# A change to a kernel

A Trainium2 kernel in Tile for eight cores. Each change is traced through the code before it is run; then its result is given, and at the end why.

## The inputs

From the reference program:

~~~python
D_MODEL = 1024
BATCH = 1
SEQ = 1024
DEPTH = 2
N_META = 16
BLOCK = 128
MLA_HEADS = 4
Q_LORA = 256
KV_LORA = 256
QK_NOPE = 128
QK_ROPE = 64
QK_HEAD = QK_NOPE + QK_ROPE
V_HEAD = 128
MLA_WIDTH = MLA_HEADS * V_HEAD
RET_HEADS = 4
RET_HEAD = 128
RET_WIDTH = RET_HEADS * RET_HEAD
MIX_WIDTH = MLA_WIDTH + RET_WIDTH
IN_SIZES = (Q_LORA, KV_LORA, QK_ROPE, RET_WIDTH, RET_WIDTH, RET_WIDTH, RET_WIDTH)
N_IN = sum(IN_SIZES)
D_FF = -(-(8 * D_MODEL) // (3 * 256)) * 256
ROPE_BASE = 10000.0
EPS = 1e-6
NEG_INF = -1e30
kernel_name = "hybrid_mla_retention_swiglu"
_drawn_inputs = setup_float32
def setup_float32(seed: int = 0) -> dict:
    key = jax.random.key(0)
    ks = jax.random.split(key, 20)
    def w(k, shape, fan_in):
        return jax.random.normal(k, shape, jnp.float32) * fan_in ** -0.5
    def gain(k, shape):
        return 1.0 + 0.02 * jax.random.normal(k, shape, jnp.float32)
    return {
        "x": jax.random.normal(ks[0], (BATCH, SEQ, D_MODEL), jnp.float32),
        "meta_tokens": jax.random.normal(ks[1], (N_META, D_MODEL), jnp.float32),
        "attn_norm_g": gain(ks[2], (DEPTH, D_MODEL)),
        "w_in": w(ks[3], (DEPTH, D_MODEL, N_IN), D_MODEL),
        "q_a_norm_g": gain(ks[4], (DEPTH, Q_LORA)),
        "w_q_b": w(ks[5], (DEPTH, Q_LORA, MLA_HEADS * QK_HEAD), Q_LORA),
        "kv_a_norm_g": gain(ks[6], (DEPTH, KV_LORA)),
        "w_kv_b": w(ks[7], (DEPTH, KV_LORA, MLA_HEADS * (QK_NOPE + V_HEAD)), KV_LORA),
        "q_norm_g": gain(ks[8], (DEPTH, QK_HEAD)),
        "k_norm_g": gain(ks[9], (DEPTH, QK_HEAD)),
        "mla_out_norm_g": gain(ks[10], (DEPTH, MLA_WIDTH)),
        "ret_norm_g": gain(ks[11], (DEPTH, RET_WIDTH)),
        "ret_norm_b": 0.02 * jax.random.normal(ks[12], (DEPTH, RET_WIDTH), jnp.float32),
        "w_out": w(ks[13], (DEPTH, MIX_WIDTH, D_MODEL), MIX_WIDTH),
        "ffn_norm_g": gain(ks[14], (DEPTH, D_MODEL)),
        "w_gate_up": w(ks[15], (DEPTH, D_MODEL, 2 * D_FF), D_MODEL),
        "w_down": w(ks[16], (DEPTH, D_FF, D_MODEL), D_FF),
    }
def setup_float32(seed=0):
    import zlib
    import numpy as np
    out = dict(_drawn_inputs(seed))
    spreads = {}
    factors = {'q_a_norm_g': 4.605,
     'q_norm_g': 4.995,
     'k_norm_g': 4.458,
     'mla_out_norm_g': 3.331,
     'ret_norm_g': 6.061,
     'ret_norm_b': 5.621,
     'ffn_norm_g': 3.393}
    for name, (base, spread) in spreads.items():
        noise = np.random.default_rng([zlib.crc32(name.encode()), seed]).standard_normal(out[name].shape)
        drawn = base * np.exp(spread * noise) if base else spread * noise
        out[name] = __import__('jax').numpy.asarray(drawn.astype(out[name].dtype))
    for name, factor in factors.items():
        out[name] = (out[name] * factor).astype(out[name].dtype)
    return out
def setup_inputs():
    return {k: jnp.asarray(v).astype(jnp.bfloat16) for k, v in setup_float32(0).items()}
~~~

## The kernel

This version passes the check below. Parts that the changes do not touch are left out, as marked.

~~~python
import ml_dtypes
import numpy as np
import concourse.bass as bass
import concourse.tile as tile
from concourse import mybir
from concourse.replica_groups import get_hbm_peer
F32 = mybir.dt.float32
BF = mybir.dt.bfloat16
FH = mybir.dt.float16
ACT = mybir.ActivationFunctionType
ALU = mybir.AluOpType
AX = mybir.AxisListType
ALL = ("core_a", "core_b", "hbm")
GROUPS = [list(range(8))]
T = 130
EPS = 1e-6
NEG = -1e30
def input_shard_spec():
    return {"x": (None, ALL, None), "meta_tokens": (ALL, None)}
def host_tables():
    gam = 1.0 - 2.0 ** (-5.0 - np.arange(4, dtype=np.float64))
    lg = np.log(gam)
    idx = np.arange(128, dtype=np.float64)
    ks = 128.0 ** -0.5
    t = {}
    rope = np.zeros((8, 128, 4, T), np.float32)
    mask = np.zeros((8, 128, 1024), np.float32)
    coef = np.zeros((8, 128, 40), np.float32)
    mmask = np.full((8, 128, 64), NEG, np.float32)
    mdec = np.zeros((8, 128, 64), np.float32)
    def ang(dim, pos):
        inv = (10000.0 ** (-np.arange(0, dim, 2, dtype=np.float32) / np.float32(dim))).astype(np.float32)
        return (pos.astype(np.float32)[:, None] * inv[None, :]).astype(np.float32)
    for c in range(8):
# ... lines 35 to 37 left out
        rope[c, :, 0] = np.tile(np.cos(am).T, (4, 1))
        rope[c, :, 1] = np.tile(np.sin(am).T, (4, 1))
        rope[c, :, 2] = np.tile(np.cos(ar).T, (2, 1))
        rope[c, :, 3] = np.tile(np.sin(ar).T, (2, 1))
# ... lines 42 to 48 left out
        for h in range(4):
            for i in range(2):
                n = 2 * c + i
                mmask[c, h * 32 + 2:h * 32 + 32] = 0.0
                for k in range(n + 1):
                    mmask[c, h * 32 + i, h * 16 + k] = 0.0
                    mdec[c, h * 32 + i, h * 16 + k] = np.exp((n - 15) * lg[h])
    t["rope"] = rope.reshape(8 * 128, 4 * T)
    t["mask"] = mask.reshape(8 * 128, 1024).astype(ml_dtypes.bfloat16)
    zeta = np.stack([np.exp((127 - idx) * lg[h]) * ks for h in range(4)], 1)
# ... lines 59 to 67 left out
    def rot(D, n):
        m = np.zeros((128, 128))
        for b in range(n):
            for i in range(D // 2):
                m[b * D + i, b * D + i + D // 2] = -1.0
                m[b * D + i + D // 2, b * D + i] = 1.0
        return m
# ... lines 75 to 88 left out
def kernel(tc, ins, outs):
    nc = tc.nc
    V, S, G, P, SY = nc.vector, nc.scalar, nc.gpsimd, nc.tensor, nc.sync
# ... lines 92 to 96 left out
    with ExitStack() as st:
# ... lines 98 to 101 left out
        def mm(shape=(128, 512), dt=F32, n=None):
            return pp.tile(list(shape), dt, name="mm", tag="mm", bufs=8)
        SH = {"kh16": ("x16", 2), "rv16": ("x16", 2), "qh16": ("x16", 2), "rk_": ("rn", 1), "rqn": ("rn", 1), "sqn": ("sqn", 1),
              "sqn2": ("sqn", 1), "xt": ("b2k", 2), "mt": ("b2k", 2), "sq": ("b2k", 2), "om": ("b2k", 2), "hT": ("hg", 1), "identf": ("tt", 1), "onm": ("onm", 1), "on": ("on", 4),
              "sS0": ("aa", 1), "sS1": ("hg", 1)}
        def act(name, shape, dt, bufs=1):
            tag, bufs = SH.get(name, (name, bufs))
            return ap_.tile(list(shape), dt, name=name, tag=tag, bufs=bufs)
        def bc(ap, shape):
            return ap.to_broadcast(list(shape))
        st.enter_context(tc.manual_schedule(engines={mybir.EngineType.PE, mybir.EngineType.Activation, mybir.EngineType.DVE, mybir.EngineType.SP, mybir.EngineType.Pool}))
        ones = cp.tile([128, 768], BF, name="ones")
# ... lines 114 to 116 left out
        dum = cp.tile([128, 512], BF, name="dum")
        V.memset(dum[:], 0.0)
        epsc = cp.tile([128, 2], F32, name="epsc")
        V.memset(epsc[:, 0:1], EPS)
        V.memset(epsc[:, 1:2], 192 * EPS)
        def warm(n):
            pw = mm([128, 512])
            for i in range(n):
                P.matmul(pw[:], dum[:, 0:128], dum[:], start=True, stop=True)
        ga1 = cp.tile([16, 128], BF, name="ga1")
# ... lines 127 to 130 left out
        rope = cp.tile([128, 4, T], F32, name="rope")
        G.dma_start(out=rope[:].rearrange("p a t -> p (a t)"), in_=tabs["rope"][bass.ds(pid * 128, 128), :])
        ga2 = cp.tile([12, 256], BF, name="ga2")
        V.memset(ga2[:], 0.0)
        gb = cp.tile([40, 128], BF, name="gb")
# ... lines 136 to 138 left out
        mats = cp.tile([128, 640], FH, name="mats")
        S.dma_start(out=mats[:], in_=tabs["mats"][:, :])
        pc = cp.tile([128, 172], F32, name="pc")
        G.dma_start(out=pc[:], in_=tabs["percore"][bass.ds(pid * 128, 128), :])
        mask = cp.tile([128, 1024], BF, name="mask")
        G.dma_start(out=mask[:], in_=tabs["mask"][bass.ds(pid * 128, 128), :])
        S.dma_start(out=ga2[4:8, 0:128], in_=ins["q_a_norm_g"].rearrange("l (k p) -> (l k) p", p=128))
        S.dma_start(out=ga2[10:12, 0:192], in_=ins["q_norm_g"][:, :])
        cst = cp.tile([128, 1536], FH, name="cst")
# ... lines 148 to 161 left out
        qrz = cp.tile([128, 4, T], FH, name="qrz")
        V.memset(qrz[:], 0.0)
        pmz2 = cp.tile([128, 2, 128], FH, name="pmz2")
        V.memset(pmz2[:], 0.0)
        qmz = cp.tile([128, 3, 4, 32], FH, name="qmz")
        V.memset(qmz[:], 0.0)
        sz = cp.tile([128, 2, 128], FH, name="sz")
        V.memset(sz[:], 0.0)
        mallv = cp.tile([128, 512], FH, name="mallv")
        G.memset(mallv[:], 0.0)
        diag = cp.tile([128, 32, 128], FH, name="diag")
        def gains(nm, g_, n, w_=1):
            gf = cp.tile([128, w_, n], F32, name=nm + "f")
            pg = mm([128, w_, n], BF)
            for i in range(w_):
                P.transpose(pg[:, i], g_[:, 128 * i:128 * i + 128], identb[0:n, 0:n])
            V.tensor_copy(out=gf[:], in_=pg[:])
            return gf[:].rearrange("p w n -> p (w n)")
        for c in range(8):
            G.tensor_tensor(diag[:, 4 * c:4 * c + 4, :], bc(mats[:, 0:128].unsqueeze(1), [128, 4, 128]),
                            bc(pc[:, 4 * c:4 * c + 4].unsqueeze(2), [128, 4, 128]), op=ALU.mult)
        h = cp.tile([128, 8, T], F32, name="h")
        warm(5)
# ... lines 185 to 190 left out
        V.tensor_copy(out=h[:, 0:4, 0:128], in_=pst[0][:])
        S.copy(h[:, 4:8, 0:128], pst[1][:])
        V.tensor_copy(out=h[:, :, 128:130], in_=psm[:])
        GN = gains("ga1", ga1, 16)
        def ring(name, shape, tag="ring", bufs=7):
            return wp.tile(list(shape), BF, name=name, tag=tag, bufs=bufs)
        queue = []
        def wdma(out, in_, after=None):
            d = SY.dma_start(out=out, in_=in_)
            queue.append(d)
            if after is not None:
                tc.add_manual_dep(d.ins, after.ins.name, mybir.DependencyInfo(mybir.DependencyClass.Sync, mybir.DependencyReason.DATA),
                                  reason="behind the exchange")
            if len(queue) > 3:
                tc.add_manual_dep(d.ins, queue[-4].ins.name, mybir.DependencyInfo(mybir.DependencyClass.Sync, mybir.DependencyReason.DATA),
                                  reason="bounded queue")
        def wload(l):
            w = {"late": [], "later": []}
            win = ins["w_in"][l].rearrange("(k p) n -> p k n", p=128)
            wa = wp.tile([128, 8, 576], BF, name="wa", tag="wa", bufs=1)
            wdma(wa[:, :, 256:576], win[:, :, 256:576])
            wkv = wp.tile([128, 2, 1024], BF, name="wkv", tag="wkv", bufs=1)
            wdma(wkv[:], ins["w_kv_b"][l].rearrange("(k p) n -> p k n", p=128))
            wdma(wa[:, :, 0:256], win[:, :, 0:256])
            wq = wp.tile([128, 2, 768], BF, name="wq", tag="wq", bufs=1)
            w["a"], w["kv"], w["q"] = wa, wkv, wq
            for i, nm in ((1, "rk"), (2, "rv"), (0, "rq"), (3, "rg")):
                t = ring("w" + nm, [128, 8, 512])
                w[nm] = t
                def rload(k, after=None, t=t, i=i):
                    wdma(t[:, k:k + 4], win[:, k:k + 4, 576 + 512 * i:1088 + 512 * i], after)
                if l == 0 and nm != "rk":
                    w["late"] += [lambda after=None, f=rload: f(0, after), lambda after=None, f=rload: f(4, after)]
                    if nm == "rq":
                        w["late"].append(lambda after=None: wdma(cst[:], tabs["cst"][:, :]))
                else:
                    rload(0)
                    rload(4)
# ... lines 229 to 234 left out
            for i in range(2):
# ... lines 236 to 238 left out
                for k in (0, 2):
                    f = lambda after=None, t=t, k=k, kk=kk: wdma(t[:, k:k + 2], wo[:, kk + k:kk + k + 2, :], after)
                    if l == 0:
                        w["later"].append(f)
                    else:
                        f()
            return w
        def fload(l, w, after):
            tags = {"g5": ("kt", 1), "g6": ("vu", 2), "g7": ("vu", 2), "d4": ("kt", 1)}
            wg = ins["w_gate_up"][l].rearrange("(k p) n -> p k n", p=128)
            if l == 0:
                tags = {"g5": ("kt", 1), "d1": ("vu", 2), "d2": ("vu", 2)}
                for i in range(6):
                    n = 256 if i < 5 else 128
                    t = ring("wg%d" % i, [128, 8, 512], *tags.get("g%d" % i, ("ring", 7)))
                    wdma(t[:, :, 0:n], wg[:, :, bass.ds(half + 256 * i, n)], after if i == 0 else None)
                    wdma(t[:, :, 256:256 + n], wg[:, :, bass.ds(half + (2816 + 256 * i), n)])
                    w["g%d" % i] = t
                for i in range(3):
                    t = ring("wd%d" % i, [128, 4, 1024], *tags.get("d%d" % i, ("ring", 7)))
                    for k in range(0, 4 if i < 2 else 3, 2):
                        n = 2 if i < 2 or k == 0 else 1
                        wdma(t[:, k:k + n, :], ins["w_down"][l, bass.ds(half + 128 * (4 * i + k), 128 * n), :].rearrange("(k p) n -> p k n", p=128))
                    w["d%d" % i] = t
                return
            for i in range(11):
                t = ring("wg%d" % i, [128, 8, 512], *tags.get("g%d" % i, ("ring", 7)))
                wdma(t[:, :, 0:256], wg[:, :, 256 * i:256 * i + 256], after if i == 0 else None)
                wdma(t[:, :, 256:512], wg[:, :, 2816 + 256 * i:2816 + 256 * i + 256])
                w["g%d" % i] = t
            wd = ins["w_down"][l].rearrange("(k p) n -> p k n", p=128)
            for i in range(6):
                n = 4 if i < 5 else 2
                if l == 1:
                    t = ring("wd%d" % i, [128, 16, 256], *tags.get("d%d" % i, ("ring", 7)))
# ... lines 274 to 283 left out
        def powm(o, i, eps):
            S.activation(o, i, ACT.Ln, bias=epsc[:, 0:1] if eps == EPS else epsc[:, 1:2])
            S.activation(o, o, ACT.Exp, scale=-0.5)
        GRP = ((0, 3), (3, 3), (6, 2))
        class Norm:
            def __init__(self, gain, TT):
                self.gain, self.TT = gain, TT
                self.hg = act("hg", [128, 8, T], F32)
                self.sq = act("sq", [128, 8, T], BF)
                self.ps = None
            def feed(self, a, n):
                S.activation(self.sq[:, a:a + n, 0:self.TT], h[:, a:a + n, 0:self.TT], ACT.Square)
            def sums(self, a, n):
                if self.ps is None:
                    self.ps = mm([128, T])
                for k in range(a, a + n):
                    P.matmul(self.ps[:, 0:self.TT], o1024, self.sq[:, k, 0:self.TT], start=k == 0, stop=k == 7)
            def scale(self, a, n, eng):
                eng.tensor_tensor(self.hg[:, a:a + n, 0:self.TT], h[:, a:a + n, 0:self.TT],
                                bc(self.gain[:, a:a + n].unsqueeze(2), [128, n, self.TT]), op=ALU.mult)
            def finish(self):
                TT = self.TT
                warm(4)
                hn = act("hn", [128, 8, T], FH)
                rs = act("rs", [128, T], F32)
                powm(rs[:, 0:TT], self.ps[:, 0:TT], EPS)
                for a in range(0, 6, 2):
                    V.tensor_tensor(hn[:, a:a + 2, 0:TT], self.hg[:, a:a + 2, 0:TT],
                                    bc(rs[:, 0:TT].unsqueeze(1), [128, 2, TT]), op=ALU.mult)
                for k in (6, 7):
                    V.scalar_tensor_tensor(hn[:, k, 0:TT], h[:, k, 0:TT], self.gain[:, k:k + 1], rs[:, 0:TT], op0=ALU.mult, op1=ALU.mult)
                return hn
        def lin(ps, w, c0, n, src, t0, t1):
            for k in range(8):
                P.matmul(ps, w[:, k, c0:c0 + n], src[:, k, t0:t1], start=k == 0, stop=k == 7)
        na = Norm(GN[:, 0:8], T)
        w = wload(0)
# ... lines 321 to 326 left out
        for l in range(2):
            first = l == 0
            TQ = T if first else 128
            hn = na.finish()
            KT = wp.tile([128, 2, 8, 3, T], FH, name="KT", tag="kt", bufs=1)
            VA = wp.tile([128, 8, 512], FH, name="VA", tag="vu", bufs=2)
            UA = wp.tile([128, 8, 528], FH, name="UA", tag="vu", bufs=2)
            ko, qo = off["k_norm_g"], off["q_norm_g"]
            go, bo = off["ret_norm_g"] + 4 * l, off["ret_norm_b"] + 4 * l
            def two(t, j, TT):
                if isinstance(t, list):
                    return t[j][:, :, 0:TT]
                return t[:, j, 0:2 * T].rearrange("p (a t) -> p a t", a=2)[:, :, 0:TT]
            def linear(w_, nm_, TT, js, pb):
                for j in js:
                    for i in range(2):
                        lin(two(pb, j, TT)[:, i], w_[nm_], 256 * j + 128 * i, 128, hn, 0, TT)
# ... lines 344 to 371 left out
            if first:
                V.tensor_copy(out=ga2[:, 192:256], in_=ga2[:, 128:192])
                GA = gains("ga2", ga2, 12, 2)
# ... lines 375 to 389 left out
            for i in range(2):
                V.tensor_tensor(kr[:, i, :], prd[:, i, :], rope[:, i, :], op=ALU.mult)
            V.tensor_tensor(krr[:], kr[:, 0, :], kr[:, 1, :], op=ALU.add)
            prk = [mm([128, 2, T])]
            if first:
                warm(2)
            else:
                linear(w, "rk", T, (0,), prk)
            pss2 = mm([128, T])
# ... lines 399 to 419 left out
            def q_sum():
                for j in range(2):
                    psq = mm([128, 2, T])
                    for i in range(2):
                        P.matmul(psq[:, i, 0:TQ], o1, sqn2[:, 2 * j + i, 0:TQ], start=True, stop=False)
                        P.matmul(psq[:, i, 0:TQ], opar[i], sqr[:, j, 0:TQ], start=False, stop=True)
                    powm(rqn[:, 2 * j:2 * j + 2, 0:TQ], psq[:, :, 0:TQ], 192 * EPS)
            def q_rope():
                prt = mm([128, 2, T])
                for j in range(2):
                    P.matmul(prt[:, j, 0:TQ], r64T, qr16[:, j, 0:TQ], start=True, stop=True)
                t1 = act("t1", [128, 2, T], F32, bufs=2)
                t2 = act("t2", [128, 2, T], F32, bufs=2)
                V.tensor_tensor(t1[:, :, 0:TQ], qr16[:, :, 0:TQ], bc(rope[:, 0:1, 0:TQ], [128, 2, TQ]), op=ALU.mult)
                V.tensor_tensor(t2[:, :, 0:TQ], prt[:, :, 0:TQ], bc(rope[:, 1:2, 0:TQ], [128, 2, TQ]), op=ALU.mult)
                V.tensor_tensor(t1[:, :, 0:TQ], t1[:, :, 0:TQ], t2[:, :, 0:TQ], op=ALU.add)
                return t1
            def q_norm(j, t1):
                V.scalar_tensor_tensor(qn[:, 2 * j:2 * j + 2, 0:TQ], two(pq, j, TQ), GA[:, qo + l:qo + l + 1],
                                       rqn[:, 2 * j:2 * j + 2, 0:TQ], op0=ALU.mult, op1=ALU.mult)
                for p_ in range(2):
                    sl = slice(64 * p_, 64 * p_ + 64)
                    V.tensor_tensor(qrz[sl, 2 * j + p_, 0:TQ], t1[sl, j, 0:TQ], rqn[sl, 2 * j + p_, 0:TQ], op=ALU.mult)
            pk = [mm([128, 2, T]), mm([128, 2, T])]
            for j in range(2):
# ... lines 445 to 453 left out
            for j in range(2):
# ... lines 455 to 461 left out
                for p_ in range(2):
                    sl = slice(64 * p_, 64 * p_ + 64)
                    klast = V.tensor_tensor(ksend[sl, j, 2, :], krr[sl, :], rk_[sl, 2 * j + p_, :], op=ALU.mult)
            if first:
                q_lin()
                warm(2)
                qt = q_rope()
                warm(2)
            S.copy(vsend[:], pv[:])
            pvm = mm([2, 512])
            for k in range(2):
                P.matmul(pvm[:], ckn[:, k, 128:130], wv[:, k, :, 128:256], start=k == 0, stop=k == 1)
            S.copy(mvsend[:], pvm[:])
            with tc.collective(replica_groups=GROUPS, shared_outs=[KT[:], VA[:], mallv[:]], sems=4, stream="kv") as cc:
                inc = []
                for j in range(2):
                    inc.append(cc.remote_dma_broadcast_einops(KT[:, j].rearrange("p r a t -> p r (a t)"),
                                                              ksend[:, j].rearrange("p a t -> p (a t)"),
                                                              remote_sem=cc.sems[j], repeat="R p f -> S p R f"))
                i3 = cc.remote_dma_broadcast_einops(mallv[0:16, :], mvsend[:], remote_sem=cc.sems[3], repeat="R p f -> S (R p) f")
                inc.append(cc.remote_dma_broadcast_einops(VA[:], vsend[:], remote_sem=cc.sems[2], repeat="R p f -> S p R f"))
                for j in range(2):
                    cc.wait_inc(cc.sems[j], inc[j], acquire=[KT[:, j]])
                cc.wait_inc(cc.sems[3], i3, acquire=[mallv[:]])
                cc.wait_inc(cc.sems[2], inc[2], acquire=[VA[:]])
            for i, f in enumerate(w["late"]):
                f(klast if i == 1 else None)
            def rk_lin(j):
                if j or first:
                    while len(prk) <= j:
                        prk.append(mm([128, 2, T]))
                    linear(w, "rk", T, (j,), prk)
            def rk_copy(j):
                S.copy(kh16[:, 2 * j:2 * j + 2, :], two(prk, j, T))
            def rot(src, j, TT):
                pr = mm([128, 2, T])
                for i in range(2):
                    P.matmul(pr[:, i, 0:TT], r128T, src[:, 2 * j + i, 0:TT], start=True, stop=True)
                return pr
            def rk_rope(j):
                pr = rot(kh16, j, T)
                t1 = act("t1", [128, 2, T], F32, bufs=2)
                t2 = act("t2", [128, 2, T], F32, bufs=2)
                V.tensor_tensor(t1[:], two(prk, j, T), bc(rope[:, 2:3, :], [128, 2, T]), op=ALU.mult)
                V.tensor_tensor(t2[:], pr[:], bc(rope[:, 3:4, :], [128, 2, T]), op=ALU.mult)
                V.tensor_tensor(kh[:, 2 * j:2 * j + 2, :], t1[:], t2[:], op=ALU.add)
            def rv_lin(j):
                pv_ = mm([128, 2, T])
                for i in range(2):
                    lin(pv_[:, i], w["rv"], 256 * j + 128 * i, 128, hn, 0, T)
                S.copy(rv16[:, 2 * j:2 * j + 2, :], pv_[:])
            usend = act("usend", [128, 528], FH)
            kz = act("kz", [128, 4, 128], FH)
            rv = act("rv", [128, 4, 128], FH)
            def u_k():
                pkt = mm([128, 4, 128], FH)
                for i in range(4):
                    P.transpose(pkt[:, i, :], kh[:, i, 0:128], ident)
                V.tensor_tensor(kz[:], pkt[:], bc(zeta.unsqueeze(2), [128, 4, 128]), op=ALU.mult)
            def u_v():
                pv2 = mm([128, 4, 128], FH)
                for i in range(4):
                    P.transpose(pv2[:, i, :], rv16[:, i, 0:128], ident)
                S.copy(rv[:], pv2[:])
                G.tensor_tensor(usend[:, 512:520].rearrange("p (h t) -> p h t", h=4), kh[:, :, 128:130],
                                mzeta.rearrange("p (h t) -> p h t", h=4), op=ALU.mult)
                G.tensor_copy(out=usend[:, 520:528].rearrange("p (h t) -> p h t", h=4), in_=rv16[:, :, 128:130])
            def u_send():
                pu = mm([128, 4, 128])
                for i in range(4):
                    P.matmul(pu[:, i, :], kz[:, i, :], rv[:, i, :], start=True, stop=True)
                ucp = S.copy(usend[:, 0:512], pu[:].rearrange("p a f -> p (a f)"))
                with tc.collective(replica_groups=GROUPS, shared_outs=[UA[:]], sems=1, stream="u") as cc:
                    i2 = cc.remote_dma_broadcast_einops(UA[:], usend[:], remote_sem=cc.sems[0], repeat="R p f -> S p R f")
                    cc.wait_inc(cc.sems[0], i2, acquire=[UA[:]])
                for i, f in enumerate(w["later"]):
                    f(ucp if i == 0 else None)
                fload(l, w, None if first else ucp)
            qh16 = act("qh16", [128, 4, T], FH)
            qx = act("qx", [128, 4, 128], FH)
            sg = act("sg", [128, 4, T], F32)
            sgb = act("sgb", [128, 4, T], F32)
            srt = act("srt", [128, 4, 128], FH)
            def rq_lin(j):
                ps = mm([128, 2, T])
                for i in range(2):
                    lin(ps[:, i, 0:TQ], w["rq"], 256 * j + 128 * i, 128, hn, 0, TQ)
                S.copy(qh16[:, 2 * j:2 * j + 2, 0:TQ], ps[:, :, 0:TQ])
            def rq_rot(j):
                pr = rot(qh16, j, TQ)
                t1 = act("t1", [128, 2, T], F32, bufs=2)
                t2 = act("t2", [128, 2, T], F32, bufs=2)
                (V if first else G).tensor_tensor(t1[:, :, 0:TQ], qh16[:, 2 * j:2 * j + 2, 0:TQ], bc(rope[:, 2:3, 0:TQ], [128, 2, TQ]), op=ALU.mult)
                V.tensor_tensor(t2[:, :, 0:TQ], pr[:, :, 0:TQ], bc(rope[:, 3:4, 0:TQ], [128, 2, TQ]), op=ALU.mult)
                V.tensor_tensor(qh[:, 2 * j:2 * j + 2, 0:TQ], t1[:, :, 0:TQ], t2[:, :, 0:TQ], op=ALU.add)
                G.tensor_tensor(qx[:, 2 * j:2 * j + 2], qh[:, 2 * j:2 * j + 2, 0:128], xi.rearrange("p (h t) -> p h t", h=4)[:, 2 * j:2 * j + 2],
                                op=ALU.mult)
            def rg_lin(j):
                ps = mm([128, 2, T])
                for i in range(2):
                    lin(ps[:, i, 0:TQ], w["rg"], 256 * j + 128 * i, 128, hn, 0, TQ)
                return lambda: V.tensor_scalar(sg[:, 2 * j:2 * j + 2, 0:TQ], ps[:, :, 0:TQ], -40.0, None, op0=ALU.max)
            def silu_gate(j):
                th = act("th", [128, 2, T], F32, bufs=2)
                sj = sg[:, 2 * j:2 * j + 2, 0:TQ]
                S.activation(th[:, :, 0:TQ], sj, ACT.Exp, scale=-1.0)
                S.activation(th[:, :, 0:TQ], th[:, :, 0:TQ], ACT.Ln, bias=1.0)
                S.activation(th[:, :, 0:TQ], th[:, :, 0:TQ], ACT.Exp, scale=-1.0)
                G.tensor_tensor(sj, th[:, :, 0:TQ], sj, op=ALU.mult)
                G.tensor_tensor(sgb[:, 2 * j:2 * j + 2, 0:TQ], sj, bc(GB[:, bo + 2 * j:bo + 2 * j + 2].unsqueeze(2), [128, 2, TQ]), op=ALU.mult)
                G.tensor_tensor(sj, sj, bc(GB[:, go + 2 * j:go + 2 * j + 2].unsqueeze(2), [128, 2, TQ]), op=ALU.mult)
            def inner():
                psr = mm([128, 4, 128])
                for i in range(4):
                    P.matmul(psr[:, i, :], kh[:, i, 0:128], qh[:, i, 0:128], start=True, stop=True)
                V.tensor_tensor(srt[:], psr[:], dec.rearrange("p (h t) -> p h t", h=4), op=ALU.mult)
            sc = float(192.0 ** 0.5)
            mo = off["mla_out_norm_g"] + 4 * l
            mx = act("mx", [128, 4], F32)
            smm = act("smm", [128, 4, 16], F32)
            nb = act("nb", [128, 4], F32)
            ssum = act("ssum", [128, 8], F32)
            oss = act("oss", [128, 8], F32)
            y = act("y", [128, 8, T], FH)
            hd = {}
            def metascores(j):
                psm_ = mm([128, 2, 16])
                for i in range(2):
                    hh = 2 * j + i
                    P.matmul(psm_[:, i, :], qn[:, hh, 0:128], KT[:, j, :, i, 128:130], start=True, stop=False)
                    P.matmul(psm_[:, i, :], qrz[:, hh, 0:128], KT[:, j, :, 2, 128:130], start=False, stop=True)
                V.tensor_reduce(mx[:, 2 * j:2 * j + 2], psm_[:], axis=AX.X, op=ALU.max)
                S.copy(smm[:, 2 * j:2 * j + 2], psm_[:])
            def scores(hh):
                mh = act("mh", [128, 2], F32, bufs=2)
                sS = act("sS%d" % (hh % 2), [128, 1024], F32)
                for a in range(2):
                    pS = mm([128, 512])
                    P.matmul(pS[:], qn[:, hh, 0:128], KT[:, hh // 2, 4 * a:4 * a + 4, hh % 2, 0:128], start=True, stop=False)
                    P.matmul(pS[:], qrz[:, hh, 0:128], KT[:, hh // 2, 4 * a:4 * a + 4, 2, 0:128], start=False, stop=True)
                    V.tensor_tensor_reduce(out=sS[:, 512 * a:512 * a + 512], in0=pS[:], in1=mask[:, 512 * a:512 * a + 512], scale=1.0,
                                           scalar=mx[:, hh:hh + 1], op0=ALU.add, op1=ALU.max, accum_out=mh[:, a:a + 1])
                V.tensor_scalar(nb[:, hh:hh + 1], mh[:, 1:2], mh[:, 0:1], -sc, op0=ALU.max, op1=ALU.mult)
                hd["S", hh] = sS
            def probs(hh):
                pr_ = act("pr_", [128, 1024], FH, bufs=2)
                S.activation(pr_[:], hd["S", hh][:], ACT.Exp, bias=nb[:, hh:hh + 1], scale=sc, accum_out=ssum[:, hh:hh + 1])
                S.activation(pmz2[:, hh % 2, 0:16], smm[:, hh, :], ACT.Exp, bias=nb[:, hh:hh + 1], scale=sc, accum_out=ssum[:, 4 + hh:5 + hh])
                s_ = ssum[:, hh:hh + 1]
                hd["P", hh] = pr_
            def turn(hh):
                pT = mm([128, 8, 128], FH)
                for i in range(8):
                    P.transpose(pT[:, i, :], hd["P", hh][:, 128 * i:128 * i + 128], ident)
                pX = mm([128, 128], FH)
                P.transpose(pX[:], pmz2[:, hh % 2, :], ident)
                pt = act("pt", [128, 8, 128], FH, bufs=2)
                V.tensor_copy(out=pt[:], in_=pT[:])
                ptm = act("ptm", [128, 128], FH, bufs=2)
                V.tensor_copy(out=ptm[:], in_=pX[:])
                hd["T", hh] = (pt, ptm)
            def values(hh):
                pt, ptm = hd["T", hh]
                hd["O", hh] = mm([128, 128])
                po = hd["O", hh][:]
                P.matmul(po, ptm[:], mallv[:, 128 * hh:128 * hh + 128], start=True, stop=False)
                for i in range(8):
                    P.matmul(po, pt[:, i, :], VA[:, i, 128 * hh:128 * hh + 128], start=False, stop=i == 7)
            def rms_rows(po_, l2, ss, nm):
                junk = act("osq", [128, 128], BF)
                S.activation(junk[:], po_, ACT.Square, scale=128.0 ** -0.5, accum_out=ss)
                S.activation(ss, ss, ACT.Ln, bias=l2)
                S.activation(ss, ss, ACT.Exp, scale=-0.5)
                o = act(nm, [128, 128], FH, bufs=2)
                S.activation(o[:], po_, ACT.Copy, scale=ss)
                return o
            def on_a(hh):
                s_ = ssum[:, hh:hh + 1]
                V.tensor_tensor(s_, s_, ssum[:, 4 + hh:5 + hh], op=ALU.add)
                V.tensor_scalar(oss[:, 4 + hh:5 + hh], s_, s_, EPS, op0=ALU.mult, op1=ALU.mult)
                hd["N", hh] = rms_rows(hd["O", hh][:], oss[:, 4 + hh:5 + hh], oss[:, hh:hh + 1], "on")
            def yout(hh):
                pY = mm([128, 128], FH)
                P.transpose(pY[:], hd["N", hh][:], ident)
                S.activation(y[:, hh, 0:128], pY[:], ACT.Copy, scale=GB[:, mo + hh:mo + hh + 1])
            def stack(src, nm, n=128):
                ps = mm([128, 128])
                for hh in range(4):
                    P.matmul(ps[:], reph[0:n, 128 * hh:128 * hh + 128], src[0:n, 128 * hh:128 * hh + 128], start=hh == 0, stop=hh == 3)
                b = act(nm, [128, 128], FH)
                V.tensor_copy(out=b[:], in_=ps[:])
                return b
            def gnorm(po_, nh, nm):
# ... lines 655 to 661 left out
                def done():
                    V.scalar_tensor_tensor(mv[:, 0:nh, 0], mv[:, 0:nh, 0], -1.0, mv[:, 0:nh, 1], op0=ALU.mult, op1=ALU.mult)
                    o = act(nm, [128, 4, 128], FH)
                    for i in range(nh):
                        if i % 2 == 0:
                            V.tensor_scalar(o[:, i, :], po_[:, i, :], mv[:, i, 1:2], mv[:, i, 0:1], op0=ALU.mult, op1=ALU.add)
                        else:
                            S.activation(o[:, i, :], po_[:, i, :], ACT.Identity, scale=mv[:, i, 1:2], bias=mv[:, i, 0:1])
                    return o
                return done
            def metatok():
                um = act("um", [128, 2, 4, 16], FH)
                for i in range(2):
                    G.tensor_copy(out=um[:, i].rearrange("p h (r t) -> p h r t", r=8),
                                  in_=UA[:, :, 512 + 8 * i:520 + 8 * i].rearrange("p r (h t) -> p h r t", h=4))
                hd["um"] = um
            def metaturn():
                um = hd["um"]
                pmt = mm([16, 8, 128], FH)
                for i in range(8):
                    P.transpose(pmt[:, i, :], um[:, i // 4, i % 4, :], ident)
                return pmt
            def metacopy(pmt):
                kvm = act("kvm", [16, 8, 128], FH)
                V.tensor_copy(out=kvm[:], in_=pmt[:])
                hd["kvm"] = kvm
            def metastate():
                kvm = hd["kvm"]
                pu0 = mm([128, 4, 128])
                for i in range(4):
                    P.matmul(pu0[:, i, :], kvm[:, i, :], kvm[:, 4 + i, :], start=True, stop=True)
                u0 = act("u0", [128, 4, 128], FH)
                S.copy(u0[:], pu0[:])
                return u0
            def state_a(i0, i1):
                if i0 == 0:
                    hd["st"] = mm([128, 4, 128])
                for i in range(i0, i1):
                    for c in range(7):
                        P.matmul(hd["st"][:, i, :], diag[:, 4 * c + 4 + i, :], UA[:, c, 128 * i:128 * i + 128], start=i == 0 and c == 0, stop=False)
            def state_b(u0):
                for i in range(4):
                    P.matmul(hd["st"][:, i, :], diag[:, i, :], u0[:, i, :], start=False, stop=i == 3)
                sst = act("sst", [128, 4, 128], FH)
                S.copy(sst[:, 0:2], hd["st"][:, 0:2])
                V.tensor_copy(out=sst[:, 2:4], in_=hd["st"][:, 2:4])
                return sst
            def cross(sst):
                por = mm([128, 4, 128])
                for i in range(4):
                    P.matmul(por[:, i, :], srt[:, i, :], rv[:, i, :], start=True, stop=False)
                    P.matmul(por[:, i, :], qx[:, i, :], sst[:, i, :], start=False, stop=True)
                return gnorm(por, 4, "orn")
            def yret(orn):
                prT = mm([128, 4, 128], FH)
                tt = act("tt", [128, 4, 128], F32)
                for i in range(4):
                    P.transpose(prT[:, i, :], orn[:, i, :], ident)
                V.tensor_tensor(tt[:], prT[:], sg[:, :, 0:128], op=ALU.mult)
                V.tensor_tensor(y[:, 4:8, 0:128], tt[:], sgb[:, :, 0:128], op=ALU.add)
            def mq_q():
                for i, src in enumerate((qn, qrz)):
                    G.tensor_copy(out=qmz[:, i, :, 0:2], in_=src[:, :, 128:130])
            def mq_scores():
                qm = [qmz[:, i].rearrange("p h i -> p (h i)") for i in range(2)]
                pm_ = mm([128, 4, 16])
                for hh in range(4):
                    P.matmul(pm_[:, hh, :], qm[0], KT[:, hh // 2, :, hh % 2, 128:130], start=True, stop=False)
                    P.matmul(pm_[:, hh, :], qm[1], KT[:, hh // 2, :, 2, 128:130], start=False, stop=True)
                smq = act("smq", [128, 64], F32)
                mq = act("mq", [128, 2], F32)
                V.tensor_tensor(smq[:], pm_[:].rearrange("p h k -> p (h k)"), mmask, op=ALU.add)
                V.tensor_reduce(mq[:, 0:1], smq[:], axis=AX.X, op=ALU.max)
                V.tensor_scalar(mq[:, 1:2], mq[:, 0:1], -sc, None, op0=ALU.mult)
                sume = act("sume", [128, 3], F32)
                S.activation(sz[:, 0, 0:64], smq[:], ACT.Exp, bias=mq[:, 1:2], scale=sc, accum_out=sume[:, 0:1])
                V.tensor_scalar(sume[:, 1:2], sume[:, 0:1], sume[:, 0:1], EPS, op0=ALU.mult, op1=ALU.mult)
                hd["sume"] = sume
            def mq_mla():
                vst = stack(mallv, "vst")
                pzt = mm([128, 128], FH)
                P.transpose(pzt[:], sz[:, 0, :], ident)
                szt = act("szt", [128, 128], FH, bufs=2)
                V.tensor_copy(out=szt[:], in_=pzt[:])
                hd["mq"] = szt, vst
            def mq_mla_o():
                szt, vst = hd["mq"]
                pom = mm([128, 128])
                P.matmul(pom[:], szt[:], vst[:], start=True, stop=True)
                sume = hd["sume"]
                hd["onm"] = rms_rows(pom[:], sume[:, 1:2], sume[:, 2:3], "onm")
            def mq_mla_y():
                pmT = mm([128, 128], FH)
                P.transpose(pmT[:], hd["onm"][:], ident)
                v0 = pmT[:].rearrange("p (h i) -> p h i", h=4)
                V.tensor_tensor(y[:, 0:4, 128:130], v0[:, :, 0:2], bc(GB[:, mo:mo + 4].unsqueeze(2), [128, 4, 2]), op=ALU.mult)
            def mq_k():
                G.tensor_copy(out=qmz[:, 2, :, 0:2], in_=qh[:, :, 128:130])
            def mq_ret():
                prm = mm([128, 64])
                P.matmul(prm[:], qmz[:, 2].rearrange("p h i -> p (h i)"), hd["um"][:, 0].rearrange("p h k -> p (h k)"), start=True, stop=True)
                V.tensor_tensor(sz[:, 1, 0:64], prm[:], mdec, op=ALU.mult)
                hd["rst"] = stack(hd["kvm"][:, 4:8].rearrange("p a f -> p (a f)"), "rst", 16)
            def mq_ret_t():
                pzt = mm([128, 128], FH)
                P.transpose(pzt[:], sz[:, 1, :], ident)
                szt = act("szt", [128, 128], FH, bufs=2)
                V.tensor_copy(out=szt[:], in_=pzt[:])
                hd["mr"] = szt
            def mq_ret_o():
                pom = mm([128, 1, 128])
                P.matmul(pom[:, 0, :], hd["mr"][:], hd["rst"][:], start=True, stop=True)
                return gnorm(pom, 1, "orm")
            def mq_ret_y(orm):
                pmT = mm([128, 128], FH)
                P.transpose(pmT[:], orm[:, 0, :], ident)
                v1 = pmT[:].rearrange("p (h i) -> p h i", h=4)
                tm = act("tm", [128, 4, 2], F32)
                V.tensor_tensor(tm[:], v1[:, :, 0:2], sg[:, :, 128:130], op=ALU.mult)
                V.tensor_tensor(y[:, 4:8, 128:130], tm[:], sgb[:, :, 128:130], op=ALU.add)
            def acc3():
                return [mm([128, 3, T]) for g in range(3)]
            pg3 = []
            ko = (0, 1, 2, 3, 4, 5, 6, 7)
            def wout(ks, gs=(0, 1, 2)):
                if not pg3:
                    pg3.extend(acc3())
                for g in gs:
                    o0, n = GRP[g]
                    for k in ks:
                        for i in range(n):
                            oc = o0 + i
                            wt = w["o%d" % (k // 4)][:, k % 4]
                            P.matmul(pg3[g][:, i, 0:TQ], wt[:, 128 * oc:128 * oc + 128], y[:, k, 0:TQ], start=k == ko[0] and i == 0,
                                     stop=k == ko[-1] and i == n - 1)
            if first:
                q_sum()
                rk_lin(0)
                q_norm(0, qt)
                rk_copy(0)
                rk_lin(1)
                q_norm(1, qt)
                rk_copy(1)
                rk_rope(0)
                rk_rope(1)
                mq_q()
                GB = gains("gb", gb, 40)
                warm(4)
            else:
                q_lin()
                rk_lin(1)
                qt = q_rope()
                for j in range(2):
                    rk_copy(j)
                for j in range(2):
                    rk_rope(j)
                q_sum()
                rv_lin(0)
                q_norm(0, qt)
                q_norm(1, qt)
                rv_lin(1)
                u_k()
                u_v()
                rq_lin(0)
                u_send()
                rq_lin(1)
                rq_rot(0)
                rq_rot(1)
                rg_lin(0)()
                metatok()
                silu_gate(0)
            metascores(0)
            scores(0)
            scores(1)
            probs(0)
            metascores(1)
            if first:
                scores(2)
                probs(1)
                u_k()
                rv_lin(0)
                turn(0)
                rv_lin(1)
                scores(3)
                u_v()
                values(0)
                probs(2)
                u_send()
                turn(1)
                probs(3)
                on_a(0)
                rq_lin(0)
                turn(2)
                values(1)
                on_a(1)
                rq_lin(1)
                rq_rot(0)
                metatok()
                turn(3)
                values(2)
                on_a(2)
                g0 = rg_lin(0)
                rq_rot(1)
                mq_k()
                pmt = metaturn()
                mq_scores()
                metacopy(pmt)
                g0()
                values(3)
                u0 = metastate()
                on_a(3)
                silu_gate(0)
                g1 = rg_lin(1)
                inner()
                state_a(0, 4)
                g1()
                mq_mla()
                mq_ret()
                yout(0)
                silu_gate(1)
                sst = state_b(u0)
                mq_mla_o()
                mq_ret_t()
                yout(1)
                gn = cross(sst)
                yout(2)
                gm = mq_ret_o()
                mq_mla_y()
                yout(3)
                wout((0, 1))
                orn = gn()
                orm = gm()
                wout((2,))
                yret(orn)
                wout((3,))
                mq_ret_y(orm)
            else:
                pmt = metaturn()
                metacopy(pmt)
                scores(2)
                probs(1)
                u0 = metastate()
                turn(0)
                scores(3)
                state_a(0, 4)
                values(0)
                probs(2)
                sst = state_b(u0)
                inner()
                g1 = rg_lin(1)
                turn(1)
                probs(3)
                gn = cross(sst)
                on_a(0)
                values(1)
                turn(2)
                g1()
                silu_gate(1)
                on_a(1)
                turn(3)
                values(2)
                orn = gn()
                on_a(2)
                yout(0)
                values(3)
                yret(orn)
                yout(1)
                on_a(3)
                wout((0, 1))
                yout(2)
                yout(3)
                wout((2, 3))
            warm(3)
            nf = Norm(GB[:, off["ffn_norm_g"] + 8 * l:off["ffn_norm_g"] + 8 * l + 8], TQ)
            warm(2)
            for g, (o0, n) in enumerate(GRP):
                wout((4, 5, 6, 7), (g,))
                V.tensor_tensor(h[:, o0:o0 + n, 0:TQ], h[:, o0:o0 + n, 0:TQ], pg3[g][:, 0:n, 0:TQ], op=ALU.add)
                nf.feed(o0, n)
                if g < 2:
                    nf.scale(o0, n, (G, V)[g])
            warm(3)
            for o0, n in GRP:
                nf.sums(o0, n)
            hf = nf.finish()
            aa = act("aa", [128, 22, T], BF)
            def gate_up(src, i, c0, n):
                pg = mm([128, 2, T])
                pu_ = mm([128, 2, T])
                for j in range(n):
                    lin(pg[:, j, 0:TQ], w["g%d" % i], 128 * j, 128, src, 0, TQ)
                for j in range(n):
                    lin(pu_[:, j, 0:TQ], w["g%d" % i], 256 + 128 * j, 128, src, 0, TQ)
                th = act("th", [128, 2, T], F32, bufs=2)
                S.activation(th[:, 0:n, 0:TQ], pg[:, 0:n, 0:TQ], ACT.Tanh, scale=0.5)
                tg = act("tg", [128, 2, T], F32, bufs=2)
                V.scalar_tensor_tensor(tg[:, 0:n, 0:TQ], th[:, 0:n, 0:TQ], 1.0, pg[:, 0:n, 0:TQ], op0=ALU.add, op1=ALU.mult)
                V.tensor_tensor(aa[:, c0:c0 + n, 0:TQ], pu_[:, 0:n, 0:TQ], tg[:, 0:n, 0:TQ], op=ALU.mult)
            if not first:
                for i in range(11):
                    gate_up(hf, i, 2 * i, 2)
                break
            def to_peer(pairs, stream):
                with tc.collective(replica_groups=GROUPS, shared_outs=[o for o, i_ in pairs], sems=len(pairs), stream=stream) as cc:
                    for arm in tc.SwitchCoreId([mybir.EngineType.Pool], n=128):
                        to = get_hbm_peer(arm.pa)
                        for q, (o, i_) in enumerate(pairs):
                            cc.remote_dma(o, i_, remote_sem=cc.sems[q], pid=to.peer_pid, routing_id=to.peer_routing_id,
                                          dma_engine_mask=to.peer_dma_mask)
                    for q, (o, i_) in enumerate(pairs):
                        cc.wait_inc(cc.sems[q], 16, acquire=[o])
            hfp = act("hfp", [128, 8, T], FH)
            yrecv = act("yrecv", [128, 8, T], FH)
            to_peer([(hfp[:], hf[:])], "p")
            for src, c0 in ((hf, 0), (hfp, 11)):
                for i in range(3):
                    gate_up(src, i, c0 + 2 * i, 2)
            for i in range(3, 6):
                for src, c0 in ((hfp, 11), (hf, 0)):
                    gate_up(src, i, c0 + 2 * i, 2 if i < 5 else 1)
            S.preload_act_table_set("natural_log_exp_and_others")
            w2 = wload(1)
            def down(acc, g, c0):
                o0, n = GRP[g]
                for k in range(11):
                    for i in range(n):
                        P.matmul(acc[g][:, i, :], w["d%d" % (k // 4)][:, k % 4, 128 * (o0 + i):128 * (o0 + i) + 128], aa[:, c0 + k, :],
                                 start=k == 0 and i == 0, stop=k == 10 and i == n - 1)
            ysend = act("y", [128, 8, T], FH)
            pgp = acc3()
            for g, (o0, n) in enumerate(GRP):
                down(pgp, g, 11)
                V.tensor_scalar(ysend[:, o0:o0 + n, :], pgp[g][:, 0:n, :], 0.5, None, op0=ALU.mult)
            to_peer([(yrecv[:, o0:o0 + n, :], ysend[:, o0:o0 + n, :]) for o0, n in GRP], "q")
            na = Norm(GN[:, 8:16], T)
            pgo = acc3()
            for g, (o0, n) in enumerate(GRP):
                down(pgo, g, 0)
                V.tensor_tensor(h[:, o0:o0 + n, :], h[:, o0:o0 + n, :], yrecv[:, o0:o0 + n, :], op=ALU.add)
                V.scalar_tensor_tensor(h[:, o0:o0 + n, :], pgo[g][:, 0:n, :], 0.5, h[:, o0:o0 + n, :], op0=ALU.mult, op1=ALU.add)
                na.feed(o0, n)
                if g < 2:
                    na.scale(o0, n, (G, V)[g])
                if g:
                    na.sums(*GRP[g - 1])
            warm(3)
            na.sums(*GRP[2])
            w = w2
        identf = act("identf", [128, 128], F32)
        V.tensor_copy(out=identf[:], in_=identb)
# ... lines 1012 to 1017 left out
        ev = [wp.tile([128, 2, 8, 256], BF, name="ev0", tag="wa", bufs=1), wp.tile([128, 2, 8, 256], BF, name="ev1", tag="vu", bufs=2)]
# ... lines 1019 to 1035 left out
~~~

## The check

Each version is built for the chip and then run in the instruction-level simulator with its race detector on. The run must end, and the outputs must be finite and agree with the reference within bounds. A version can fail by a data race, a semaphore race, a deadlock, NaN or inf, wrong values, a read of memory that it has not written, or a refusal by the build. The simulator fills memory that was never written with NaN and refuses most reads of bytes that still belong to an earlier tile. Tile gives a tile its slot at its first write; tiles of one tag take their slots in the order in which the code first writes them, while other ready work may be reordered; a deadlock over slots is found when the kernel is built. The race detector takes semaphore waits and drains, with what follows from them, as order. Queue order serves between TensorE's matmuls and transposes, except in the row-tile case below; on another engine it does not order a compute instruction's write after an earlier compute instruction's read, whatever the distance. It also counts as data races, when nothing orders them, two engines on one PSUM bank and 32-partition quadrant, reads included; two matmuls from different row tiles of one tiling mode into one bank and quadrant; and two Pool instructions in which different Q7 cores both read or both write the same 16 partitions, the cores being counted from each operand's start partition. A wait on an engine's compute instruction covers its earlier compute instructions. Most reads of SBUF or PSUM bytes last written under another tensor's name are refused, padding included.

## Change 1, to the kernel above

~~~diff
--- before.py
+++ after.py
@@ -551,7 +551,7 @@
                 pr = rot(qh16, j, TQ)
                 t1 = act("t1", [128, 2, T], F32, bufs=2)
                 t2 = act("t2", [128, 2, T], F32, bufs=2)
-                (V if first else G).tensor_tensor(t1[:, :, 0:TQ], qh16[:, 2 * j:2 * j + 2, 0:TQ], bc(rope[:, 2:3, 0:TQ], [128, 2, TQ]), op=ALU.mult)
+                V.tensor_tensor(t1[:, :, 0:TQ], qh16[:, 2 * j:2 * j + 2, 0:TQ], bc(rope[:, 2:3, 0:TQ], [128, 2, TQ]), op=ALU.mult)
                 V.tensor_tensor(t2[:, :, 0:TQ], pr[:, :, 0:TQ], bc(rope[:, 3:4, 0:TQ], [128, 2, TQ]), op=ALU.mult)
                 V.tensor_tensor(qh[:, 2 * j:2 * j + 2, 0:TQ], t1[:, :, 0:TQ], t2[:, :, 0:TQ], op=ALU.add)
                 G.tensor_tensor(qx[:, 2 * j:2 * j + 2], qh[:, 2 * j:2 * j + 2, 0:128], xi.rearrange("p (h t) -> p h t", h=4)[:, 2 * j:2 * j + 2],
@@ -861,64 +861,63 @@
                 values(2)
                 on_a(2)
                 g0 = rg_lin(0)
+                pmt = metaturn()
                 rq_rot(1)
                 mq_k()
-                pmt = metaturn()
-                mq_scores()
                 metacopy(pmt)
                 g0()
                 values(3)
                 u0 = metastate()
-                on_a(3)
+                mq_scores()
+                inner()
+                state_a(0, 4)
                 silu_gate(0)
                 g1 = rg_lin(1)
-                inner()
-                state_a(0, 4)
+                sst = state_b(u0)
+                on_a(3)
+                mq_mla()
                 g1()
-                mq_mla()
+                gn = cross(sst)
+                silu_gate(1)
+                yout(0)
                 mq_ret()
-                yout(0)
-                silu_gate(1)
-                sst = state_b(u0)
                 mq_mla_o()
+                yout(1)
+                orn = gn()
+                yout(2)
                 mq_ret_t()
-                yout(1)
-                gn = cross(sst)
-                yout(2)
-                gm = mq_ret_o()
                 mq_mla_y()
                 yout(3)
+                gm = mq_ret_o()
                 wout((0, 1))
-                orn = gn()
+                yret(orn)
                 orm = gm()
-                wout((2,))
-                yret(orn)
-                wout((3,))
+                wout((2, 3))
                 mq_ret_y(orm)
             else:
                 pmt = metaturn()
                 metacopy(pmt)
                 scores(2)
                 probs(1)
+                g1 = rg_lin(1)
                 u0 = metastate()
                 turn(0)
                 scores(3)
+                probs(2)
+                turn(1)
                 state_a(0, 4)
                 values(0)
-                probs(2)
+                probs(3)
                 sst = state_b(u0)
                 inner()
-                g1 = rg_lin(1)
-                turn(1)
-                probs(3)
+                g1()
+                turn(2)
                 gn = cross(sst)
                 on_a(0)
                 values(1)
-                turn(2)
-                g1()
                 silu_gate(1)
+                turn(3)
                 on_a(1)
-                turn(3)
                 values(2)
                 orn = gn()
                 on_a(2)
~~~

### Trace

1. The diff, hunk by hunk.
   - `rq_rot`: in layer 1 the `t1` product moves from `G` to `V`. It touches `t1` (2 slots), `qh16` and `rope`.
   - Layer 0: `metaturn` goes before `rq_rot(1)`. `mq_scores`, `inner` and `state_a` go up behind `metastate`; `on_a(3)`, `mq_mla` and `mq_ret` move down. `gn()` and `yret` come earlier, `mq_ret_o` goes below `yout(3)`, and `wout((2, 3))` is merged. It touches `mm` banks, `sz`, `szt`, `sg`, `y`.
   - Layer 1: `rg_lin(1)` goes before `metastate`, `g1()` stays behind `inner`. `turn` and `probs` are interleaved differently. It touches `pr_`, `pmz2`, `pt`, `ptm`, `mm`.

2. `rq_rot` on `V`: `qh16` and `t1` are SBUF tiles starting at partition 0, as is `rope`. Only `t2` reads PSUM (`pr`), one PSUM input. All operands are legal for VectorE, and the sum `t1 + t2` keeps its place behind both. Each call takes one `t1` and one `t2`, both read before it returns.

3. Layer 0, are values made before use?
   - `metatok()` sets `hd["um"]` before `metaturn`; `metacopy` then sets `kvm` before `metastate`.
   - `mq_scores` reads `qmz` 0 and 1 from `mq_q()`, and sets `sume` and `sz[:, 0]` before `mq_mla` and `mq_mla_o`.
   - `inner` follows both `rq_rot` calls, and `cross` follows `inner` and `state_b(u0)`.
   - `mq_ret` sets `rst`, `mq_ret_t` sets `mr`, and `mq_ret_o` comes after both.
   - `g1()` precedes `silu_gate(1)`, which precedes `yret` and `mq_ret_y`.
   - `wout((2, 3))` follows `yout(3)` and `mq_mla_y`.

4. Layer 0 banks (`bufs=8`). After `values(3)` the live set grows to O3, `pu0`, `pm_`, `psr`, `st`, the `rg_lin(1)` tile: at most six, with three read at once. `on_a(3)` and `g1()` follow shortly. `por` lives over `yout(0)`, `mq_ret`, `mq_mla_o`, `yout(1)`. Later the tile of `mq_ret_o` plus three `pg3` plus `prT` makes five. Program order satisfies every release.

5. Does the open group in `st` lose partial sums? `start=i == 0 and c == 0` clears bits once; `rg_lin(1)` between `state_a` and `state_b` writes another bank. The Trainium skill's PSUM page limits the clear to the one bank, so the sum survives.

6. `gnorm` is partly left out. Two were open together before; now `orn = gn()` runs before `mq_ret_o` opens the second, so overlap only shrinks.

7. Layer 1 slots. `pr_` has two: `probs(2)` reuses slot 0 after `turn(0)`, `probs(3)` slot 1 after `turn(1)`; `pmz2[:, hh % 2]` likewise. `pt`: `turn(2)` follows `values(0)`, `turn(3)` follows `values(1)`. `sS1` is rewritten in `scores(3)` after `probs(1)`. All are ordered.

8. Layer 1 banks, the held `rg_lin(1)` tile G. After it come `pu0`, pT, pX, two of `scores(3)`, pT, pX: seven, and `st` is the eighth. Would `st` be tied to G's slot? G is freed by `g1()` on `V`, behind `state_b`'s copy of `st`: with strict rotation that is a cycle.

9. Does strict rotation hold? The unchanged layer 1 decides: `prk[0]` is written, then `pss2`, two `pk`, `pvm`, two banks of `pq` (four 130-column fp32 rows are 2080 bytes), `prk[1]`, `prt`. `prt` is at least the eighth after it, while `prk[0]` is still read in `rk_rope(0)`, whose `V` product sits behind `q_rope`'s read of `prt`. Rotation would stall the passing kernel, so any free slot serves. At `st` only G is held besides tiles already read earlier in program order; with O0 and `psr` four are live. The suspicion closes.

10. Weights. `fload` and `wload` are partly left out. `rg_lin(1)` in layer 1 reads `rg` earlier, so its ring slot frees earlier. In layer 0 the last reads of `KT` (`mq_scores`) and of `UA` (`state_a`) need no FFN weight, and the `later` `w_out` loads are issued before `fload`.

11. Cross-engine order on the moved tiles comes from tracked tile accesses; no semaphore, collective or manual dependency is edited. Arithmetic and accumulation order within each group are unchanged, including `wout`, where k runs 0, 1, 2, 3.

12. The riskiest access is `state_a`'s first write to `hd["st"]` while G waits for `g1()`; it closes because few of eight banks are live and `g1()` needs nothing after itself. No fault was found; a pass is forecast, with slot handling as the remaining doubt.

Verdict before the run: it passes the check (chance of passing: 87 in 100).

### Result

The version passed the check.

## Why change 1 passed

A near version read memory that it had not written, or went out of bounds:

~~~text
concourse.bass_interp.WorkerFailure: Worker process crashed during simulation: 1 (exit code 1), 2 (exit code 1), 3 (exit code 1), 4 (exit code 1), 5 (exit code 1), 6 (exit code 1), 7 (exit code 1), 8 (exit code 1)
Worker 1 raised RuntimeError: Attempt to read data for sbuf tensor y_451 (id: 82) accessed memory that's partially uninitialized
(The other workers' errors are in this exception's `raised`, and on stderr.)
~~~

From that version to this one:

~~~diff
--- before.py
+++ after.py
@@ -887,9 +887,8 @@
                 yout(2)
                 mq_ret_t()
+                mq_mla_y()
                 yout(3)
-                wout((0,))
                 gm = mq_ret_o()
-                mq_mla_y()
-                wout((1,))
+                wout((0, 1))
                 yret(orn)
                 orm = gm()
~~~

In layer 0 `TQ = T`, so `wout` reads `y[:, k, 0:TQ]` over all 130 columns. `yout(hh)` writes only columns 0 to 127 of row `hh`. Columns 128 and 129 of rows 0 to 3 come from one line in `mq_mla_y`, the write to `y[:, 0:4, 128:130]`. Even `wout` with k = 0 therefore needs `mq_mla_y`, not only `yout(0)`.

In this version the order is `mq_mla_y()`, `yout(3)`, `gm = mq_ret_o()`, `wout((0, 1))`, so both parts of each row exist at the first matmul. The near version issued `wout((0,))` after `yout(3)` but before `mq_mla_y()`. The message names `y_451` as "partially uninitialized"; it does not name the reader, which is likely the k = 0 matmul on the two meta columns of row 0. Moving `mq_mla_y()` up and merging the calls removes that read. A write traced later cannot supply an earlier read: the message shows the refusal, and the code shows the order.

The passing kernel was protected likewise, by `mq_mla_y()` ahead of `wout((0, 1))`. Rows 4 to 7 get their meta columns from `mq_ret_y(orm)`, still ahead of `wout((4, 5, 6, 7), (g,))`. In layer 1 `TQ` is 128, so these columns are not read.

On a chip. No chip run of this version is shown, and a pass in the simulator leaves that open.

The trace in hindsight. Step 3 came nearest: it places "`wout((2, 3))`" behind `mq_mla_y`, but does not test the earlier `wout((0, 1))`, the call that the near version broke, nor the 130-column width. Step 12 therefore ranked PSUM slots as the main risk, which is not where the near version failed.

Step 1 is false in "`mq_scores`, `inner` and `state_a` go up": `mq_scores` moves down, from before `metacopy(pmt)` to behind `metastate()`; only the other two go up. Its "`on_a(3)`, `mq_mla` and `mq_ret` move down" is wrong for `mq_mla`, which the diff takes from behind `g1()` to ahead of it.

The counts in steps 8 and 9 hold: seven tiles between G and `st`, and 2080 bytes for four rows. Step 9 rests partly on the left-out `q_lin`, step 6 on `gnorm`, step 10 on `fload` and `wload`. The pass settles the slot doubt for this build.

To carry over. When calls that each write part of a tile are reordered around a matmul that reads it, compare the matmul's full column range with every writer's range: here `yout` fills 128 of the 130 columns and `mq_mla_y` the last two.
